# A change to a kernel

A Trainium2 kernel in Tile for eight cores. Each change is traced through the code before it is run; then its result is given, and at the end why.

## The inputs

From the reference program:

~~~python
D_MODEL = 2048
BATCH = 1
SEQ = 512
DEPTH = 1
CHUNK = 64
Q_BLOCK = 128
MIX_WIDTH = D_MODEL
HG_WIDTH = MIX_WIDTH // 2
SB_WIDTH = MIX_WIDTH - HG_WIDTH
HG_HEAD_DIM = 128
HG_HEADS = HG_WIDTH // HG_HEAD_DIM
SB_HEAD_DIM = 128
SB_HEADS = SB_WIDTH // SB_HEAD_DIM
D_FF = -(-(8 * D_MODEL) // (3 * 256)) * 256
IN_COLS = 4 * HG_WIDTH + 3 * SB_WIDTH
IN_SPLITS = (HG_WIDTH, 2 * HG_WIDTH, 3 * HG_WIDTH, 4 * HG_WIDTH,
             4 * HG_WIDTH + SB_WIDTH, 4 * HG_WIDTH + 2 * SB_WIDTH)
N_MOD = 6
EPS = 1e-6
TINY = 1e-30
kernel_name = "hymba_hgrn2_stickbreaking_adaln_trunk"
_drawn_inputs = setup_float32
def setup_float32(seed: int = 0) -> dict:
    key = jax.random.key(0)
    ks = jax.random.split(key, 16)
    f32 = jnp.float32
    def normal(k, shape, scale):
        return jax.random.normal(k, shape, f32) * scale
    def gain(k, shape):
        return 1.0 + 0.02 * jax.random.normal(k, shape, f32)
    return {
        'x': normal(ks[0], (BATCH, SEQ, D_MODEL), 1.0),
        'c': normal(ks[1], (BATCH, D_MODEL), 1.0),
        'norm1_g': gain(ks[2], (DEPTH, D_MODEL)),
        'w_in': normal(ks[3], (DEPTH, D_MODEL, IN_COLS), D_MODEL ** -0.5),
        'hg_lb_logits': normal(ks[4], (DEPTH, HG_WIDTH), 0.5),
        'hg_out_g': gain(ks[5], (DEPTH, HG_WIDTH)),
        'sb_q_g': gain(ks[6], (DEPTH, SB_HEAD_DIM)),
        'sb_k_g': gain(ks[7], (DEPTH, SB_HEAD_DIM)),
        'sb_out_g': gain(ks[8], (DEPTH, SB_WIDTH)),
        'w_out': normal(ks[9], (DEPTH, MIX_WIDTH, D_MODEL), MIX_WIDTH ** -0.5),
        'norm2_g': gain(ks[10], (DEPTH, D_MODEL)),
        'w_ffn_in': normal(ks[11], (DEPTH, D_MODEL, 2 * D_FF), D_MODEL ** -0.5),
        'w_ffn_out': normal(ks[12], (DEPTH, D_FF, D_MODEL), D_FF ** -0.5),
        'w_ada': normal(ks[13], (DEPTH, D_MODEL, N_MOD * D_MODEL), 0.5 * D_MODEL ** -0.5),
        'b_ada': normal(ks[14], (DEPTH, N_MOD * D_MODEL), 0.01),
    }
def setup_float32(seed=0):
    import zlib
    import numpy as np
    out = dict(_drawn_inputs(seed))
    spreads = {}
    factors = {'norm1_g': 8.0,
     'hg_out_g': 8.0,
     'sb_q_g': 8.0,
     'sb_k_g': 8.0,
     'sb_out_g': 8.0,
     'norm2_g': 8.0,
     'b_ada': 4.489}
    for name, (base, spread) in spreads.items():
        noise = np.random.default_rng([zlib.crc32(name.encode()), seed]).standard_normal(out[name].shape)
        drawn = base * np.exp(spread * noise) if base else spread * noise
        out[name] = jnp.asarray(drawn.astype(out[name].dtype))
    for name, factor in factors.items():
        out[name] = (out[name] * factor).astype(out[name].dtype)
    return out
def setup_inputs():
    return {k: jnp.asarray(v).astype(jnp.bfloat16) for k, v in setup_float32(0).items()}
~~~

## The kernel

This version passes the check below. Parts that the changes do not touch are left out, as marked.

~~~python
import numpy as np
import ml_dtypes
import concourse.bass as bass
import concourse.tile as tile
from concourse import mybir
BF = mybir.dt.bfloat16
F32 = mybir.dt.float32
U16 = mybir.dt.uint16
AF = mybir.ActivationFunctionType
OP = mybir.AluOpType
D = 2048
T = 512
FF = 5632
FFC = FF // 8
EPS = 1e-6
LN_TINY = -69.07755278982137
LEVELS = (128, 64, 32, 16, 8, 4, 2, 1)
SMALL = (16, 8, 4, 2, 1, 0)
SYNC = mybir.DependencyInfo(mybir.DependencyClass.Sync, mybir.DependencyReason.DATA)
GROUP = [list(range(8))]
def input_shard_spec():
    return {}
def _constants():
    p = np.arange(128)[:, None]
    q = np.arange(128)[None, :]
    ident = (p == q).astype(np.float32)
    neg_tri = -(p >= q).astype(np.float32)
    neg_mask = np.where(p >= q, -30000.0, 0.0)
    strict = (p < q).astype(np.float32)
    s = np.arange(128)[:, None] % 32
    t = np.arange(32)[None, :]
    lm = []
    for h in SMALL:
        if h == 0:
            lm.append(s == t)
        else:
            lm.append((s // (2 * h) == t // (2 * h)) & (s % (2 * h) < h) & (t % (2 * h) >= h))
    lm = np.concatenate([m.astype(np.float32) for m in lm], axis=1)
    return np.concatenate([ident, neg_tri, neg_mask, strict, lm], axis=1).astype(ml_dtypes.bfloat16)
def kernel(tc, ins, outs):
    nc = tc.nc
    V, S, G, PE, SP = nc.vector, nc.scalar, nc.gpsimd, nc.tensor, nc.sync
    out = outs[0]
    pid = nc.partition_id()
    table = nc.inline_tensor(_constants(), name="ctab")
    from contextlib import ExitStack
    es = ExitStack()
    with es:
        es.enter_context(tc.manual_schedule(engines={mybir.EngineType.PE, mybir.EngineType.SP}))
        P0 = es.enter_context(tc.sbuf_pool(name="p0", bufs=1))
        PA_cm = tc.sbuf_pool(name="pa", bufs=1)
        pa = PA_cm.__enter__()
        PM_cm = tc.sbuf_pool(name="pm", bufs=1)
        PM = PM_cm.__enter__()
        PS = es.enter_context(tc.psum_pool(name="ps", bufs=1))
        BUFS = {"mm": 3, "mx": 4, "acc": 1}
        def ps(shape, dt, tag, name):
            return PS.tile(shape, dt, tag=tag, bufs=BUFS[tag], name=name)
        def after(load, inst):
            tc.add_manual_dep(load.ins, inst.ins.name, SYNC, reason="keep the DMA engines free for the exchange")
        consts = P0.tile([128, 4 * 128 + 192], BF, name="consts")
        ident = consts[:, 0:128]
        neg_tri = consts[:, 128:256]
        neg_mask = consts[:, 256:384]
        strict = consts[:, 384:512]
        lmask = consts[:, 512:704].rearrange("p (l t) -> p l t", l=6)
        ones = P0.tile([128, 128], BF, name="ones")
        neg1 = P0.tile([128, 128], BF, name="neg1")
        onesf = P0.tile([8, 128], F32, name="onesf")
        eps = P0.tile([128, 1], F32, name="eps")
        identf = P0.tile([128, 128], F32, name="identf")
        G.memset(eps[:], EPS)
        G.memset(ones[:], 1.0)
        G.memset(neg1[:], -1.0)
        G.memset(onesf[:], 1.0)
        wout = P0.tile([128, 16, 256], BF, name="wout")
        every_o = P0.tile([128, 2, 8, 512], BF, name="every_o")
        every_x = P0.tile([128, 2, 8, 512], BF, name="every_x")
        every_mod = P0.tile([128, 8, 4], F32, name="every_mod")
        every_sh2 = P0.tile([128, 8, 2], BF, name="every_sh2")
        st_all = P0.tile([8, 2, 256], F32, name="st_all")
        vb = P0.tile([6, 256], BF, name="vb")
        n1rows = P0.tile([2, 128], BF, name="n1rows")
        vrows = P0.tile([6, 128], BF, name="vrows")
        VB = P0.tile([128, 14], F32, name="VB")
        VT = P0.tile([128, 6], F32, name="VT")
        modv = P0.tile([128, 12], F32, name="modv")
        A2 = P0.tile([128, 2], F32, name="A2")
        xoT = P0.tile([128, 2, T], BF, name="xoT")
        xo = P0.tile([128, 4, 256], BF, name="xo")
        g2bc = P0.tile([128, 256], F32, name="g2bc")
        csil = P0.tile([128, 16], BF, name="csil")
        crows = P0.tile([16, 128], BF, name="crows")
        SP.dma_start(out=crows[:], in_=ins["c"][0].rearrange("(a p) -> a p", p=128))
        S.dma_start(out=consts[:], in_=table[:, :])
        S.dma_start(out=vb[:], in_=ins["b_ada"][0].rearrange("(j x) -> j x", j=6)[:, bass.ds(pid * 256, 256)])
        S.dma_start(out=n1rows[:], in_=ins["norm1_g"][0, bass.ds(pid * 256, 256)].rearrange("(a p) -> a p", p=128))
        S.preload_act_table_set("natural_log_exp_and_others")
        cc_cm = tc.collective(
            replica_groups=GROUP,
            shared_outs=[every_mod[:], every_sh2[:], every_o[:], every_x[:], st_all[:]],
            sems=12)
        cc = cc_cm.__enter__()
        MOD, SH2, ST0, OO, XX = 0, 1, 2, 4, 8
        def gather(coll, dst, src, sem, pattern="R p f -> S p R f"):
            coll.remote_dma_broadcast_einops(dst, src, remote_sem=coll.sems[sem], repeat=pattern)
            coll.wait_inc(coll.sems[sem], 16, acquire=[dst])
        xt = [pa.tile([128, D], BF, tag="xt", bufs=4, name=f"xt{tb}") for tb in range(4)]
        w1 = pa.tile([128, 16, 7, 128], BF, name="w1")
        hT = pa.tile([128, 16, T], BF, name="hT")
        w_src = ins["w_in"][0].rearrange("(k p) c -> p k c", p=128)
        order = [1, 0, 5, 4, 2, 6, 3]
        ada_src = ins["w_ada"][0].rearrange("(k p) c -> p k c", p=128)
        ada = {}
        def load_ada(j, pool=pa, tag="ada", bufs=3):
            ada[j] = pool.tile([128, 16, 256], BF, tag=tag, bufs=bufs, name=f"ada{j}")
            return SP.dma_start(out=ada[j][:], in_=ada_src[:, :, bass.ds(pid * 256 + j * D, 256)])
        def load_w(c):
            return SP.dma_start(out=w1[:, :, c, :], in_=w_src[:, :, bass.ds(pid * 128 + order[c] * 1024, 128)])
        for tb in range(4):
            SP.dma_start(out=xt[tb][:], in_=ins["x"][0, tb * 128:(tb + 1) * 128, :])
        load_ada(1)
        load_ada(0)
        load_w(0)
        PTs = []
        for H in range(2):
            t = PM.tile([128, 2, 128], BF, name=f"PT{H}")
            G.memset(t[:], 0.0)
            PTs.append(t)
        pvc = ps([128, 16], BF, "acc", "pvc")
        PE.transpose(pvc[:], crows[:], ident[0:16, 0:16])
        cT = P0.tile([128, 16], F32, name="cT")
        V.tensor_copy(cT[:], pvc[:])
        ce = P0.tile([128, 16], F32, name="ce")
        S.activation(ce[:], cT[:], AF.Exp, scale=-1.0)
        V.tensor_scalar(ce[:], ce[:], 1.0, None, OP.add)
        V.reciprocal(ce[:], ce[:])
        V.tensor_tensor(csil[:], ce[:], cT[:], OP.mult)
        V.tensor_copy(identf[:], ident)
        pv = ps([128, 14], BF, "acc", "pv")
        for i in range(2):
            PE.transpose(pv[:, 6 * i:6 * i + 6], vb[:, i * 128:(i + 1) * 128], ident[0:6, 0:6])
        PE.transpose(pv[:, 12:14], n1rows[:], ident[0:2, 0:2])
        V.tensor_copy(VB[:], pv[:])
        n1g = VB[:, 12:14]
        b_of = lambda j: VB[:, 0:12].rearrange("p (i j) -> p j i", j=6)[:, j, :]
        n2g, hg_g, sb_g, sbk_g = VT[:, 0:2], VT[:, 2:3], VT[:, 3:4], VT[:, 5:6]
        sbq_g = P0.tile([128, 1], F32, name="sbq_g")
        def mod_steps(j, done=None):
            pm = ps([128, 2], F32, "mx", f"pm{j}")
            for i in range(2):
                for k in range(16):
                    PE.matmul(pm[:, i:i + 1], lhsT=ada[j][:, k, i * 128:(i + 1) * 128], rhs=csil[:, k:k + 1],
                              start=k == 0, stop=k == 15)
                    yield
            V.tensor_tensor(modv[:, 2 * j:2 * j + 2], pm[:], b_of(j), OP.add)
            if done:
                done(modv[:, 2 * j:2 * j + 2])
        def mod(j):
            for _ in mod_steps(j):
                pass
            return modv[:, 2 * j:2 * j + 2]
        fillers = []
        def fill(n=2):
            for _ in range(n):
                if not fillers:
                    return
                try:
                    next(fillers[0])
                except StopIteration:
                    fillers.pop(0)
        def flush():
            while fillers:
                fill()
        junk = PM.tile([128, D], BF, name="junk")
        rs = {}
        wrm = ps([128, 512], F32, "acc", "wrm")
        def warm(n):
            for _ in range(n):
                PE.matmul(wrm[:], lhsT=ones[:], rhs=consts[:, 0:512], start=True, stop=True)
        def x_squares(tb):
            ss = PM.tile([128, 1], F32, tag="ss", bufs=4, name=f"ss{tb}")
            if tb % 2 == 0:
                S.activation(junk[:], xt[tb][:], AF.Square, accum_out=ss[:])
            else:
                xv = xt[tb][:].rearrange("p (a f) -> p a f", a=8)
                V.scalar_tensor_tensor(hT[:, 0:8, 256:512] if tb == 1 else hT[:, 8:16, 256:512], xv, 1.0, xv,
                                       OP.mult, OP.mult, accum_out=ss[:])
            rs[tb] = ss
        def x_rstd(tb):
            r = PM.tile([128, 1], F32, tag="rs", bufs=4, name=f"r{tb}")
            S.activation(r[:], rs[tb][:], AF.Ln, bias=eps[:], scale=1.0 / D)
            S.activation(r[:], r[:], AF.Exp, scale=-0.5)
            rs[tb] = r
        def x_scale(tb):
            V.tensor_scalar(xt[tb][:], xt[tb][:], rs[tb][:], None, OP.mult)
        def transposes(H, kg):
            pt = ps([128, 4, 256], BF, "mx", f"pt{H}{kg}")
            for kk in range(4):
                for tb in range(2):
                    PE.transpose(pt[:, kk, tb * 128:(tb + 1) * 128], xt[2 * H + tb][:, (kg * 4 + kk) * 128:(kg * 4 + kk + 1) * 128], ident)
            rs["pt", H, kg] = pt
        def evacuate(H, kg):
            dst = hT[:, kg * 4:kg * 4 + 4, H * 256:(H + 1) * 256]
            if kg % 2 == 0:
                S.activation(dst, rs["pt", H, kg][:], AF.Copy)
            else:
                V.tensor_copy(dst, rs["pt", H, kg][:])
        send_mod = P0.tile([128, 4], F32, name="send_mod")
        ET = mybir.EngineType
# ... lines 211 to 244 left out
        SP.dma_start(out=vrows[0:2, :], in_=ins["norm2_g"][0, bass.ds(pid * 256, 256)].rearrange("(a p) -> a p", p=128))
        SP.dma_start(out=vrows[2:3, :], in_=ins["hg_out_g"][0:1, bass.ds(pid * 128, 128)])
        SP.dma_start(out=vrows[3:4, :], in_=ins["sb_out_g"][0:1, bass.ds(pid * 128, 128)])
        SP.dma_start(out=vrows[4:5, :], in_=ins["sb_q_g"][0:1, :])
        SP.dma_start(out=vrows[5:6, :], in_=ins["sb_k_g"][0:1, :])
        for c in range(4, 7):
            load_w(c)
        SP.dma_start(out=wout[:], in_=ins["w_out"][0].rearrange("(k p) c -> p k c", p=128)[:, :, bass.ds(pid * 256, 256)])
        SP.dma_start(out=xo[:], in_=ins["x"][0].rearrange("(a p) c -> p a c", p=128)[:, :, bass.ds(pid * 256, 256)])
# ... lines 254 to 256 left out
        for k in range(16):
# ... lines 258 to 260 left out
            else:
                V.tensor_scalar(hT[:, k, :], hT[:, k, :], a1, s1, OP.mult, OP.add)
        def proj(p, c, lo, hi, ks=range(16)):
            for k in ks:
                PE.matmul(p, lhsT=w1[:, k, c, :], rhs=hT[:, k, lo:hi], start=k == 0, stop=k == 15)
                fill()
        st = {}
        def silu(dst, p, n, nm):
            a = PM.tile([128, n], F32, tag=f"sa{n}", bufs=1 if n == 512 else 2, name=f"sa{nm}")
            V.tensor_scalar(a[:], p[:], -1.0, 40.0, OP.mult, OP.min)
            S.activation(a[:], a[:], AF.Exp)
            S.activation(a[:], a[:], AF.Ln, bias=1.0)
            S.activation(a[:], a[:], AF.Exp, scale=-1.0)
            V.tensor_tensor(dst, p[:], a[:], OP.mult)
        pf = ps([128, T], F32, "mm", "pf")
        proj(pf[:], 0, 0, T)
        a = PM.tile([128, T], F32, name="fa")
# ... lines 278 to 280 left out
        mn = PM.tile([128, T], F32, name="mn")
        V.tensor_scalar(mn[:], pf[:], LN_TINY, 0.0, OP.max, OP.min)
        kx = PM.tile([128, T], F32, name="kx")
        V.tensor_scalar(kx[:], pf[:], -1.0, 0.0, OP.mult, OP.min)
        b = PM.tile([128, T], F32, name="b")
        for H in range(2):
# ... lines 287 to 289 left out
        kk = PM.tile([128, T], BF, name="kk")
# ... lines 291 to 293 left out
        qa = PM.tile([128, T], BF, name="qa")
        silu(qa[:], pq, T, "q")
        KQ = {}
        for lg in range(2):
            E = PM.tile([128, 4, T], BF, name=f"E{lg}")
            for l2 in range(2):
                Dl = pa.tile([128, 2, T], F32, tag="xt", bufs=4, name=f"D{lg}{l2}")
# ... lines 301 to 317 left out
        e = PM.tile([128, 256], BF, name="eA")
        S.activation(e[:], b[:, 0:256], AF.Exp, bias=b[:, 255:256], scale=-1.0)
        kA = PM.tile([128, 256], BF, name="kA")
        G.tensor_tensor(kA[:], e[:], kk[:, 0:256], OP.mult)
        e = PM.tile([128, 256], BF, name="eB")
        S.activation(e[:], b[:, 256:512], AF.Exp)
        qB = PM.tile([128, 256], BF, name="qB")
        G.tensor_tensor(qB[:], e[:], qa[:, 256:512], OP.mult)
        def hg_scores(H):
            o0 = H * 256
            sc = ps([128, 320], F32, "mx", f"sc{H}")
# ... lines 329 to 337 left out
            sm = ps([128, 6, 2, 32], F32, "mx", f"sm{H}")
# ... lines 339 to 345 left out
            s128 = PM.tile([128, 128], BF, tag="s128", bufs=2, name=f"s128{H}")
            S.activation(s128[:], sc[:, 0:128], AF.Copy)
            PT = PTs[H]
# ... lines 349 to 352 left out
            m = PM.tile([128, 6, 2, 32], BF, tag="m6", bufs=1, name=f"m6{H}")
# ... lines 354 to 360 left out
        def value(tb, mid=None):
            pv2 = ps([128, 256], F32, "mm", f"pvv{tb}")
            for k in range(16):
                PE.matmul(pv2[:], lhsT=hT[:, k, tb * 128:(tb + 1) * 128], rhs=w1[:, k, 4:6, :], start=k == 0, stop=k == 15)
                fill()
                if mid and k in mid:
                    mid[k]()
            v = PM.tile([128, 2, 128], BF, name=f"v{tb}")
            S.activation(v[:], pv2[:].rearrange("p (a d) -> p a d", a=2), AF.Copy)
            st["v", tb] = v
        def norm_sq(po, nm):
            sq = PM.tile([128, 256], BF, tag="hsq", bufs=2, name=f"hsq{nm}")
            S.activation(sq[:], po[:], AF.Square)
            return sq
        def norm_scale(sq, nm):
            pn = ps([128, 256], F32, "mx", f"pn{nm}")
            PE.matmul(pn[:], lhsT=ones[:], rhs=sq[:], start=True, stop=True)
            r = PM.tile([128, 256], F32, tag="hr", bufs=2, name=f"hr{nm}")
            S.activation(r[:], pn[:], AF.Ln, bias=eps[:], scale=1.0 / 128)
            S.activation(r[:], r[:], AF.Exp, scale=-0.5)
            return r
        oS = [PM.tile([128, 2, 256], BF, name=f"oS{H}") for H in range(2)]
        gates = {}
        def send_o(H, m):
            gather(cc, every_o[:, H, :, m * 256:(m + 1) * 256], oS[H][:, m, :], OO + 2 * H + m)
        def hg_carry():
            pc = ps([128, 2, 256], F32, "mx", "pc256")
            for bl in range(2):
                PE.matmul(pc[:, bl, :], lhsT=kA[:, bl * 128:(bl + 1) * 128], rhs=qB[:], start=True, stop=True)
            c256 = PM.tile([128, 2, 256], BF, name="c256")
            S.activation(c256[:], pc[:], AF.Copy)
            st["c256"] = c256
        def hg_av(H):
            po = ps([128, 256], F32, "acc", f"pohg{H}")
            if H == 1:
                for bl in range(2):
                    PE.matmul(po[:], lhsT=st["v", bl][:, 0, :], rhs=st["c256"][:, bl, :], start=bl == 0, stop=True, skip_group_check=True)
            for bl in range(2):
                PE.matmul(po[:, bl * 128:(bl + 1) * 128], lhsT=st["v", 2 * H + bl][:, 0, :], rhs=PTs[H][:, bl, :], start=H == 0, stop=True, skip_group_check=True)
            PE.matmul(po[:, 128:256], lhsT=st["v", 2 * H][:, 0, :], rhs=st["s128", H][:], start=False, stop=True, skip_group_check=True)
            st["hg", H] = po, norm_sq(po, f"hg{H}")
        def hg_out(H):
            po, sq = st["hg", H]
            t = PM.tile([128, 256], F32, tag="hgt", bufs=2, name=f"hgt{H}")
            V.scalar_tensor_tensor(t[:], po[:], hg_g, st["sg", H][:], OP.mult, OP.mult)
            r = norm_scale(sq, f"hg{H}")
            V.tensor_tensor(oS[H][:, 0, :], t[:], r[:], OP.mult)
            send_o(H, 0)
        def gate_g(H):
            pg = ps([128, 256], F32, "mm", f"pg{H}")
            proj(pg[:], 6, H * 256, H * 256 + 256)
            sg = PM.tile([128, 256], F32, name=f"sg{H}")
            silu(sg[:], pg, 256, f"g{H}")
            st["sg", H] = sg
        knT = PM.tile([128, T], BF, name="knT")
        qnT = PM.tile([128, T], BF, name="qnT")
        def kq_proj(H, a):
            if a == 0:
                st["pkq", H] = ps([128, 2, 256], F32, "mm", f"pkq{H}")
            p = st["pkq", H]
            proj(p[:, a, :], 2 + a, H * 256, H * 256 + 256)
            if a == 1:
                sq = PM.tile([128, 2, 256], BF, tag="kqs", bufs=1, name=f"kqs{H}")
                S.activation(sq[:], p[:], AF.Square)
                st["kqs", H] = sq
        def kq_norm(H):
            p = st["pkq", H]
            pn = ps([128, 2, 256], F32, "mx", f"pnkq{H}")
            PE.matmul(pn[:], lhsT=ones[:], rhs=st["kqs", H][:], start=True, stop=True)
            r = PM.tile([128, 2, 256], F32, tag="kqr", bufs=1, name=f"kqr{H}")
            S.activation(r[:], pn[:], AF.Ln, bias=eps[:], scale=1.0 / 128)
            S.activation(r[:], r[:], AF.Exp, scale=-0.5)
            for a, gain, dst in ((0, sbk_g, knT), (1, sbq_g[:], qnT)):
                V.scalar_tensor_tensor(dst[:, H * 256:(H + 1) * 256], p[:, a, :], gain, r[:, a, :], OP.mult, OP.mult)
        def sb_groups(H):
            blocks = [(kb, max(0, kb - 2 * H) * 128) for kb in range(2 * H + 2)]
            res = []
            for i in range(0, len(blocks), 2):
                off, grp = 0, []
                for kb, q0 in blocks[i:i + 2]:
                    grp.append((kb, q0, 256 - q0, off))
                    off += 256 - q0
                res.append((grp, off))
            return res
        def sb_z(H):
            info = []
            for gi, (grp, W) in enumerate(sb_groups(H)):
                pz = ps([128, 512], F32, "mx", f"pz{H}{gi}")
                for kb, q0, n, off in grp:
                    PE.matmul(pz[:, off:off + n], lhsT=knT[:, kb * 128:(kb + 1) * 128], rhs=qnT[:, H * 256 + q0:H * 256 + 256],
                              start=True, stop=True)
                zb = PM.tile([128, 512], BF, tag="zb", bufs=3, name=f"zb{H}{gi}")
                V.tensor_copy(zb[:, 0:W], pz[:, 0:W])
                ab = PM.tile([128, 512], BF, tag="ab", bufs=2, name=f"ab{H}{gi}")
                V.tensor_scalar(ab[:, 0:W].bitcast(U16), zb[:, 0:W].bitcast(U16), 0x7FFF, None, OP.bitwise_and)
                az = PM.tile([128, 512], F32, tag="az", bufs=1, name=f"az{H}{gi}")
                S.activation(az[:, 0:W], ab[:, 0:W], AF.Exp, scale=-1.0)
                L = PM.tile([128, 2, 512], BF, tag="L", bufs=3, name=f"L{H}{gi}")
                S.activation(L[:, 1, 0:W], az[:, 0:W], AF.Ln, bias=1.0)
                V.tensor_scalar(L[:, 0, 0:W], zb[:, 0:W], 0.0, None, OP.max)
                for kb, q0, n, o in grp:
                    if kb >= 2 * H:
                        V.tensor_tensor(L[:, :, o:o + 128], L[:, :, o:o + 128], strict.unsqueeze(1).to_broadcast([128, 2, 128]), OP.mult)
                info.append((zb, L))
            st["z", H] = info
        def sb_weights(H, gi):
            groups, info = sb_groups(H), st["z", H]
            flat = [(kb, q0, n, info[g][1], o) for g, (grp, _) in enumerate(groups) for kb, q0, n, o in grp]
            grp, W = groups[gi]
            zb, L = info[gi]
            px = ps([128, 512], F32, "mx", f"px{H}{gi}")
            for kb, q0, n, o in grp:
                sub = [(px[:, o:o + n], ident, zb[:, o:o + n])]
                if kb >= 2 * H:
                    sub.append((px[:, o:o + 128], ident, neg_mask))
                sub += [(px[:, o:o + n], neg_tri, L[:, a, o:o + n]) for a in range(2)]
                for kb2, q2, n2, L2, o2 in flat:
                    if kb2 > kb:
                        for a in range(2):
                            sub.append((px[:, o + q2 - q0:o + q2 - q0 + n2], neg1[:], L2[:, a, o2:o2 + n2]))
                for i, (d, l, r) in enumerate(sub):
                    PE.matmul(d, lhsT=l, rhs=r, start=i == 0, stop=True, skip_group_check=True)
            A = PM.tile([128, 512], BF, tag="A", bufs=2, name=f"A{H}{gi}")
            S.activation(A[:, 0:W], px[:, 0:W], AF.Exp)
            st["A", H, gi] = A
        def sb_av(H):
            po = ps([128, 256], F32, "mm", f"posb{H}")
            first = True
            groups = sb_groups(H)
            for gi in reversed(range(len(groups))):
                for kb, q0, n, o in groups[gi][0]:
                    PE.matmul(po[:, q0:256], lhsT=st["v", kb][:, 1, :], rhs=st["A", H, gi][:, o:o + n], start=first,
                              stop=True, skip_group_check=True)
                    first = False
            st["sb", H] = po, norm_sq(po, f"sb{H}")
        def sb_out(H):
            po, sq = st["sb", H]
            r = norm_scale(sq, f"sb{H}")
            gates["o", H] = V.scalar_tensor_tensor(oS[H][:, 1, :], po[:], sb_g, r[:], OP.mult, OP.mult)
            send_o(H, 1)
        kq_proj(0, 0)
        kq_proj(0, 1)
        kq_proj(1, 0)
        pvl = ps([128, 6], BF, "mx", "pvl")
        PE.transpose(pvl[:], vrows[:], ident[0:6, 0:6])
        V.tensor_copy(VT[:], pvl[:])
        V.tensor_scalar(sbq_g[:], VT[:, 4:5], 128.0 ** -0.5, None, OP.mult)
        kq_norm(0)
        kq_proj(1, 1)
# ... lines 510 to 520 left out
        def set_A2(sc2):
            V.scalar_tensor_tensor(A2[:], sc2, 1.0, n2g, OP.add, OP.mult)
        def set_sh2(sh2):
            send_sh2 = P0.tile([128, 2], BF, name="send_sh2")
            V.tensor_copy(send_sh2[:], sh2)
            gather(cc, every_sh2[:], send_sh2[:], SH2)
        fillers.append(mod_steps(2))
        value(2, {7: lambda: sb_out(0), 9: lambda: hg_out(0)})
        fillers.append(mod_steps(4, set_A2))
        gate_g(1)
        hg_carry()
        fillers.append(mod_steps(3, set_sh2))
        value(3)
        sb_weights(1, 1)
        hg_av(1)
        sb_weights(1, 0)
        hg_out(1)
        sb_av(1)
        pxo = ps([128, 2, T], BF, "mx", "pxo")
        for i in range(2):
            for tb in range(4):
                PE.transpose(pxo[:, i, tb * 128:(tb + 1) * 128], xo[:, tb, i * 128:(i + 1) * 128], ident)
        V.tensor_copy(xoT[:], pxo[:])
        sb_out(1)
        flush()
        PM_cm.__exit__(None, None, None)
        PA_cm.__exit__(None, None, None)
        PB = es.enter_context(tc.sbuf_pool(name="pb", bufs=1, reuse_waits="tile"))
        wgs = [PB.tile([128, 16, 2, n], BF, name=f"wg{lo}") for lo, n in ((0, 256), (256, 256))]
        wg2 = PB.tile([128, 16, 384], BF, name="wg512")
        x2T = PB.tile([128, 2, T], F32, name="x2T")
        x2tok = PB.tile([128, 4, 256], F32, name="x2tok")
        wo = PB.tile([128, 8, 5, 256], BF, name="wo")
        woh = PB.tile([128, 4, 256], BF, name="woh")
        act_all = PB.tile([128, 5, 8, T], BF, name="act_all")
        acth = PB.tile([128, 8, T], BF, name="acth")
        f_src = ins["w_ffn_in"][0].rearrange("(k p) c -> p k c", p=128)
        def load_wg(n, gu):
            lo = 256 * n
            return SP.dma_start(out=wgs[n][:, :, gu, :], in_=f_src[:, :, bass.ds(pid * FFC + gu * FF + lo, 256)])
        def load_wg2(at, src, n):
            return SP.dma_start(out=wg2[:, :, at:at + n], in_=f_src[:, :, bass.ds(pid * FFC + src, n)])
        after(load_wg(0, 0), gates["o", 0])
        load_wg(0, 1)
        def w_out(H, parts):
            sl = slice(H * 256, (H + 1) * 256)
            if 0 in parts:
                st["x2g", H] = PB.tile([128, 2, 256], BF, name=f"x2g{H}")
                st["x2sq", H] = PB.tile([128, 2, 256], BF, name=f"x2sq{H}")
                st["pw", H] = [ps([128, 256], F32, "mm", f"pw{H}{i}") for i in range(2)]
            for i, m in [(i, m) for i in range(2) for m in parts]:
                pw = st["pw", H][i]
                for R in range(8):
                    PE.matmul(pw[:], lhsT=wout[:, m * 8 + R, i * 128:(i + 1) * 128], rhs=every_o[:, H, R, m * 256:(m + 1) * 256],
                              start=m == 0 and R == 0, stop=m == 1 and R == 7)
                    fill()
                if m == 1:
                    x2g, sq = st["x2g", H], st["x2sq", H]
                    V.scalar_tensor_tensor(x2T[:, i, sl], pw[:], modv[:, 4 + i:5 + i], xoT[:, i, sl], OP.mult, OP.add)
                    gates["x", H] = V.tensor_scalar(x2g[:, i, :], x2T[:, i, sl], A2[:, i:i + 1], None, OP.mult)
                    gather(cc, every_x[:, H, :, i * 256:(i + 1) * 256], x2g[:, i, :], XX + 2 * H + i)
                    S.activation(sq[:, i, :], x2T[:, i, sl], AF.Square)
        def send_stats(H):
            pst = ps([1, 256], F32, "mx", f"pst{H}")
            for i in range(2):
                PE.matmul(pst[:], lhsT=ones[:, 0:1], rhs=st["x2sq", H][:, i, :], start=i == 0, stop=i == 1)
            stv = PB.tile([1, 256], F32, name=f"stv{H}")
            gates["st", H] = S.activation(stv[:], pst[:], AF.Copy)
            gather(cc, st_all[:, H, :], stv[:], ST0 + H, "R p f -> S (R p) f")
        def make_x2tok(tb):
            px2 = ps([128, 256], F32, "mx", f"px2{tb}")
            for i in range(2):
                PE.transpose(px2[:, i * 128:(i + 1) * 128], x2T[:, i, tb * 128:(tb + 1) * 128], identf[:])
            V.tensor_copy(x2tok[:, tb, :], px2[:])
        with tc.manual_schedule(engines={ET.PE, ET.SP, ET.DVE, ET.Activation}):
            w_out(0, (0, 1))
        w_out(1, (0,))
        make_x2tok(0)
        send_stats(0)
        make_x2tok(1)
        flush()
        with tc.manual_schedule(engines={ET.PE, ET.SP, ET.DVE, ET.Activation}):
            w_out(1, (1,))
        def late_loads():
            after(load_wg(1, 0), gates["st", 1])
            load_wg(1, 1)
            load_wg2(0, 512, 192)
            load_wg2(256, FF + 512, 128)
            load_wg2(192, FF + 640, 64)
            o_src = ins["w_ffn_out"][0].rearrange("(r f) c -> r f c", r=8)
            for R in range(8):
                SP.dma_start(out=wo[:, R], in_=o_src[R, 0:640, bass.ds(pid * 256, 256)].rearrange("(i p) c -> p i c", p=128))
            h_src = ins["w_ffn_out"][0].rearrange("(b two f) c -> two f b c", two=2, f=FFC)
            for a2 in range(2):
                SP.dma_start(out=woh[64 * a2:64 * a2 + 64], in_=h_src[a2, 640:704, :, bass.ds(pid * 256, 256)])
        rbc = P0.tile([128, T], F32, name="rbc")
        def row_scale(H):
            prs = ps([128, 256], F32, "acc", f"prs{H}")
            PE.matmul(prs[:], lhsT=onesf[:], rhs=st_all[:, H, :], start=True, stop=True)
            r = rbc[:, H * 256:(H + 1) * 256]
            S.activation(r, prs[:], AF.Ln, bias=eps[:], scale=1.0 / D)
            S.activation(r, r, AF.Exp, scale=-0.5)
        bias = P0.tile([128, 12], F32, name="fbias")
        def ffn_w(i, g):
            if i >= 4:
                lo = 128 if i == 5 else 256 * g
                return lambda k: wg2[:, k, lo:lo + 128]
            wt, o = wgs[i // 2], (i % 2) * 128
            return lambda k: wt[:, k, g, o:o + 128]
        def bias_steps(i):
            n = 2 if i < 5 else 1
            pb = ps([128, 2], F32, "acc", f"pb{i}")
            for g in range(n):
                w = ffn_w(i, g)
                for k in range(16):
                    PE.matmul(pb[:, g:g + 1], lhsT=w(k), rhs=every_sh2[:, k // 2, (k % 2):(k % 2) + 1], start=k == 0, stop=k == 15)
                    yield
            V.tensor_copy(bias[:, 2 * i:2 * i + n], pb[:, 0:n])
        KO = [2 * r for r in range(8)] + [2 * r + 1 for r in range(8)]
        def ffn_half(p, i, g, H, nf=1):
            w = ffn_w(i, g)
            for n, k in enumerate(KO):
                PE.matmul(p[:, H * 256:(H + 1) * 256], lhsT=w(k), rhs=every_x[:, H, k // 2, (k % 2) * 256:(k % 2) * 256 + 256],
                          start=n == 0, stop=n == 15)
                fill(nf)
        def ffn_full(i, g, tag):
            w = ffn_w(i, g)
            p = ps([128, T], F32, tag, f"pf{i}{g}")
            for n, k in enumerate(KO):
                PE.matmul(p[:].rearrange("p (a t) -> p a t", a=2), lhsT=w(k),
                          rhs=every_x[:, :, k // 2, (k % 2) * 256:(k % 2) * 256 + 256], start=n == 0, stop=n == 15)
                fill()
            return p
        pfs = {}
        for i in range(2):
            for g in range(2):
                pfs[i, g] = ps([128, T], F32, "mm" if 2 * i + g < 3 else "mx", f"pf{i}{g}")
                ffn_half(pfs[i, g], i, g, 0)
                if (i, g) == (0, 0):
                    send_stats(1)
                    late_loads()
                if (i, g) == (0, 1):
                    row_scale(0)
                    make_x2tok(2)
                    make_x2tok(3)
        load_ada(5, PB, "adal", 1)
        for i in range(2):
            fillers.append(bias_steps(i))
            for g in range(2):
                ffn_half(pfs[i, g], i, g, 1)
            if i == 0:
                flush()
                row_scale(1)
        flush()
        every_out = every_o[:].rearrange("p a r f -> p (a r f)").rearrange("p (b r c) -> p b r c", b=4, r=8)
        cc_cm.__exit__(None, None, None)
        cc2 = es.enter_context(tc.collective(
            replica_groups=GROUP, shared_outs=[act_all[:], acth[:], every_o[:]], sems=11))
        def ffn_act(i, pgt, pup):
            M = 128 if i < 5 else 64
            g1t = PB.tile([M, T], F32, tag="g1t", bufs=2, name=f"g1t{i}")
            u1t = PB.tile([M, T], F32, tag="u1t", bufs=2, name=f"u1t{i}")
            at = PB.tile([M, T], BF, tag="at", bufs=3, name=f"at{i}")
            V.tensor_tensor(g1t[:], pgt, rbc[0:M, :], OP.mult)
            V.tensor_tensor(u1t[:], pup, rbc[128 - M:, :] if M == 64 else rbc[:], OP.mult)
            S.activation(g1t[:], g1t[:], AF.Silu, bias=bias[0:M, 2 * i:2 * i + 1])
            ub = bias[:, 2 * i + 1:2 * i + 2]
            if M == 64:
                V.tensor_copy(bias[0:64, 11:12], bias[64:128, 10:11])
                ub = bias[0:64, 11:12]
            V.scalar_tensor_tensor(at[:], u1t[:], ub, g1t[:], OP.add, OP.mult)
            gather(cc2, act_all[:, i] if i < 5 else acth[0:64], at[:], i)
        def late_g2():
            g2 = modv[:, 10:12]
            pg2 = ps([128, 256], F32, "acc", "pg2")
            for i in range(2):
                PE.matmul(pg2[:, i * 128:(i + 1) * 128], lhsT=g2[:, i:i + 1].to_broadcast([128, 128]), rhs=identf[:], start=True, stop=True)
            V.tensor_copy(g2bc[:], pg2[:])
        for i in range(2):
            ffn_act(i, pfs[i, 0][:], pfs[i, 1][:])
        for i in (2, 3, 5, 4):
            tag = "mx" if i == 2 else "mm"
            fillers.append(bias_steps(i))
            pgt = ffn_full(i, 0, tag)
            if i == 5:
                flush()
                ffn_act(i, pgt[0:64], pgt[64:128])
                S.dma_start(out=acth[64:128].rearrange("p (b two) t -> p b two t", two=2)[:, :, 0, :],
                            in_=acth[0:64].rearrange("p (b two) t -> p b two t", two=2)[:, :, 1, :])
            else:
                if i == 4:
                    flush()
                    fillers.append(mod_steps(5))
                pup = ffn_full(i, 1, tag)
                flush()
                ffn_act(i, pgt[:], pup[:])
        def ffn_out(py, tb, blocks, lo=0, hi=256):
            for i in blocks:
                for R in range(4 if i == 5 else 8):
                    lh = acth[:, 2 * R, tb * 128:(tb + 1) * 128] if i == 5 else act_all[:, i, R, tb * 128:(tb + 1) * 128]
                    rh = woh[:, R, lo:hi] if i == 5 else wo[:, R, i, lo:hi]
                    PE.matmul(py[:], lhsT=lh, rhs=rh, start=i == 0 and R == 0, stop=i == 4 and R == 7)
        def finish(py, tb, sem, lo=0, hi=256):
            t = PB.tile([128, hi - lo], F32, tag=f"yt{hi - lo}", bufs=2, name=f"yt{tb}{lo}")
            V.tensor_tensor(t[:], py[:], g2bc[:, lo:hi], OP.mult)
            y = PB.tile([128, hi - lo], BF, tag=f"y{hi - lo}", bufs=2, name=f"y{tb}{lo}")
            V.tensor_tensor(y[:], t[:], x2tok[:, tb, lo:hi], OP.add)
            gather(cc2, every_out[:, tb, :, lo:hi], y[:], sem)
            SP.dma_start(out=out[0, tb * 128:(tb + 1) * 128, :].rearrange("p (r c) -> p r c", r=8)[:, :, lo:hi],
                         in_=every_out[:, tb, :, lo:hi])
        pys = [ps([128, 256], F32, "mm", f"py{tb}") for tb in range(2)]
        with tc.manual_schedule(engines={mybir.EngineType.PE, mybir.EngineType.SP, mybir.EngineType.DVE}):
            ffn_out(pys[0], 0, (0, 1, 2, 3, 5))
            late_g2()
# ... lines 735 to 746 left out
~~~

## The check

Each version is built for the chip and then run in the instruction-level simulator with its race detector on. The run must end, and the outputs must be finite and agree with the reference within bounds. A version can fail by a data race, a semaphore race, a deadlock, NaN or inf, wrong values, a read of memory that it has not written, or a refusal by the build. The simulator fills memory that was never written with NaN and refuses most reads of bytes that still belong to an earlier tile. Tile gives a tile its slot at its first write; tiles of one tag take their slots in the order in which the code first writes them, while other ready work may be reordered; a deadlock over slots is found when the kernel is built.

## Change 1, to the kernel above

~~~diff
--- before.py
+++ after.py
@@ -5,6 +5,7 @@
 from concourse import mybir
 BF = mybir.dt.bfloat16
 F32 = mybir.dt.float32
+F16 = mybir.dt.float16
 U16 = mybir.dt.uint16
 AF = mybir.ActivationFunctionType
 OP = mybir.AluOpType
@@ -65,7 +66,11 @@
         strict = consts[:, 384:512]
         lmask = consts[:, 512:704].rearrange("p (l t) -> p l t", l=6)
         ones = P0.tile([128, 128], BF, name="ones")
-        neg1 = P0.tile([128, 128], BF, name="neg1")
+        neg1 = P0.tile([128, 128], F16, name="neg1")
+        half = P0.tile([128, 384], F16, name="half")
+        ident_h, neg_tri_h, neg_mask_h = half[:, 0:128], half[:, 128:256], half[:, 256:384]
+        onecol = P0.tile([128, 1], F32, name="onecol")
+        G.memset(onecol[:], 1.0)
         onesf = P0.tile([8, 128], F32, name="onesf")
         eps = P0.tile([128, 1], F32, name="eps")
         identf = P0.tile([128, 128], F32, name="identf")
@@ -135,8 +140,11 @@
         S.activation(ce[:], cT[:], AF.Exp, scale=-1.0)
         V.tensor_scalar(ce[:], ce[:], 1.0, None, OP.add)
         V.reciprocal(ce[:], ce[:])
+        csilf = P0.tile([128, 16], F32, name="csilf")
         V.tensor_tensor(csil[:], ce[:], cT[:], OP.mult)
+        G.tensor_copy(csilf[:], csil[:])
         V.tensor_copy(identf[:], ident)
+        G.tensor_copy(half[:], consts[:, 0:384])
         pv = ps([128, 14], BF, "acc", "pv")
         for i in range(2):
             PE.transpose(pv[:, 6 * i:6 * i + 6], vb[:, i * 128:(i + 1) * 128], ident[0:6, 0:6])
@@ -146,6 +154,29 @@
         b_of = lambda j: VB[:, 0:12].rearrange("p (i j) -> p j i", j=6)[:, j, :]
         n2g, hg_g, sb_g, sbk_g = VT[:, 0:2], VT[:, 2:3], VT[:, 3:4], VT[:, 5:6]
         sbq_g = P0.tile([128, 1], F32, name="sbq_g")
+        def mod_sum(j, eng, pool, done):
+            if eng is G:
+                prod = pool.tile([128, 4, 256], F32, name=f"prod{j}")
+                acc = pool.tile([128, 256], F32, name=f"acc{j}")
+                for q in range(4):
+                    G.tensor_tensor(prod[:], ada[j][:, 4 * q:4 * q + 4, :], csilf[:, 4 * q:4 * q + 4].unsqueeze(2).to_broadcast([128, 4, 256]), OP.mult)
+                    G.tensor_tensor(prod[:, 0:2], prod[:, 0:2], prod[:, 2:4], OP.add)
+                    if q:
+                        G.tensor_tensor(prod[:, 0], prod[:, 0], prod[:, 1], OP.add)
+                    G.tensor_tensor(acc[:], acc[:] if q else prod[:, 1], prod[:, 0], OP.add)
+            else:
+                acc = pool.tile([128, 256], F32, name=f"acc{j}")
+                eng.tensor_scalar(acc[:], ada[j][:, 0, :], csilf[:, 0:1], None, OP.mult)
+                for k in range(1, 16):
+                    eng.scalar_tensor_tensor(acc[:], ada[j][:, k, :], csilf[:, k:k + 1], acc[:], OP.mult, OP.add)
+            def finish_mod():
+                pm = ps([128, 2], F32, "mx", f"pm{j}")
+                for i in range(2):
+                    PE.matmul(pm[:, i:i + 1], lhsT=acc[:, i * 128:(i + 1) * 128], rhs=onecol[:], start=True, stop=True)
+                V.tensor_tensor(modv[:, 2 * j:2 * j + 2], pm[:], b_of(j), OP.add)
+                if done:
+                    done(modv[:, 2 * j:2 * j + 2])
+            return finish_mod
         def mod_steps(j, done=None):
             pm = ps([128, 2], F32, "mx", f"pm{j}")
             for i in range(2):
@@ -449,18 +480,20 @@
                 for kb, q0, n, off in grp:
                     PE.matmul(pz[:, off:off + n], lhsT=knT[:, kb * 128:(kb + 1) * 128], rhs=qnT[:, H * 256 + q0:H * 256 + 256],
                               start=True, stop=True)
-                zb = PM.tile([128, 512], BF, tag="zb", bufs=3, name=f"zb{H}{gi}")
-                V.tensor_copy(zb[:, 0:W], pz[:, 0:W])
-                ab = PM.tile([128, 512], BF, tag="ab", bufs=2, name=f"ab{H}{gi}")
+                zb = PM.tile([128, 512], F16, tag="zb", bufs=3, name=f"zb{H}{gi}")
+                V.tensor_scalar(zb[:, 0:W], pz[:, 0:W], 60000.0, -60000.0, OP.min, OP.max)
+                ab = PM.tile([128, 512], F16, tag="ab", bufs=2, name=f"ab{H}{gi}")
                 V.tensor_scalar(ab[:, 0:W].bitcast(U16), zb[:, 0:W].bitcast(U16), 0x7FFF, None, OP.bitwise_and)
+                L = PM.tile([128, 512], F16, tag="L", bufs=3, name=f"L{H}{gi}")
+                V.tensor_scalar(L[:, 0:W], zb[:, 0:W], 0.0, None, OP.max)
                 az = PM.tile([128, 512], F32, tag="az", bufs=1, name=f"az{H}{gi}")
                 S.activation(az[:, 0:W], ab[:, 0:W], AF.Exp, scale=-1.0)
-                L = PM.tile([128, 2, 512], BF, tag="L", bufs=3, name=f"L{H}{gi}")
-                S.activation(L[:, 1, 0:W], az[:, 0:W], AF.Ln, bias=1.0)
-                V.tensor_scalar(L[:, 0, 0:W], zb[:, 0:W], 0.0, None, OP.max)
+                sp = PM.tile([128, 512], F16, tag="sp", bufs=2, name=f"sp{H}{gi}")
+                S.activation(sp[:, 0:W], az[:, 0:W], AF.Ln, bias=1.0)
+                V.tensor_tensor(L[:, 0:W], L[:, 0:W], sp[:, 0:W], OP.add)
                 for kb, q0, n, o in grp:
                     if kb >= 2 * H:
-                        V.tensor_tensor(L[:, :, o:o + 128], L[:, :, o:o + 128], strict.unsqueeze(1).to_broadcast([128, 2, 128]), OP.mult)
+                        V.tensor_tensor(L[:, o:o + 128], L[:, o:o + 128], strict, OP.mult)
                 info.append((zb, L))
             st["z", H] = info
         def sb_weights(H, gi):
@@ -470,14 +503,13 @@
             zb, L = info[gi]
             px = ps([128, 512], F32, "mx", f"px{H}{gi}")
             for kb, q0, n, o in grp:
-                sub = [(px[:, o:o + n], ident, zb[:, o:o + n])]
+                sub = [(px[:, o:o + n], ident_h, zb[:, o:o + n])]
                 if kb >= 2 * H:
-                    sub.append((px[:, o:o + 128], ident, neg_mask))
-                sub += [(px[:, o:o + n], neg_tri, L[:, a, o:o + n]) for a in range(2)]
+                    sub.append((px[:, o:o + 128], ident_h, neg_mask_h))
+                sub.append((px[:, o:o + n], neg_tri_h, L[:, o:o + n]))
                 for kb2, q2, n2, L2, o2 in flat:
                     if kb2 > kb:
-                        for a in range(2):
-                            sub.append((px[:, o + q2 - q0:o + q2 - q0 + n2], neg1[:], L2[:, a, o2:o2 + n2]))
+                        sub.append((px[:, o + q2 - q0:o + q2 - q0 + n2], neg1[:], L2[:, o2:o2 + n2]))
                 for i, (d, l, r) in enumerate(sub):
                     PE.matmul(d, lhsT=l, rhs=r, start=i == 0, stop=True, skip_group_check=True)
             A = PM.tile([128, 512], BF, tag="A", bufs=2, name=f"A{H}{gi}")
@@ -529,7 +561,7 @@
         fillers.append(mod_steps(4, set_A2))
         gate_g(1)
         hg_carry()
-        fillers.append(mod_steps(3, set_sh2))
+        finish3 = mod_sum(3, G, PM, set_sh2)
         value(3)
         sb_weights(1, 1)
         hg_av(1)
@@ -543,6 +575,7 @@
         V.tensor_copy(xoT[:], pxo[:])
         sb_out(1)
         flush()
+        finish3()
         PM_cm.__exit__(None, None, None)
         PA_cm.__exit__(None, None, None)
         PB = es.enter_context(tc.sbuf_pool(name="pb", bufs=1, reuse_waits="tile"))
@@ -614,12 +647,27 @@
             for a2 in range(2):
                 SP.dma_start(out=woh[64 * a2:64 * a2 + 64], in_=h_src[a2, 640:704, :, bass.ds(pid * 256, 256)])
         rbc = P0.tile([128, T], F32, name="rbc")
+        sbc = P0.tile([128, T], F32, name="sbc")
+        sh2f = P0.tile([128, 8, 2], F32, name="sh2f")
+        xc = every_o
         def row_scale(H):
             prs = ps([128, 256], F32, "acc", f"prs{H}")
             PE.matmul(prs[:], lhsT=onesf[:], rhs=st_all[:, H, :], start=True, stop=True)
             r = rbc[:, H * 256:(H + 1) * 256]
+            q = sbc[:, H * 256:(H + 1) * 256]
             S.activation(r, prs[:], AF.Ln, bias=eps[:], scale=1.0 / D)
+            S.activation(q, r, AF.Exp, scale=0.5)
             S.activation(r, r, AF.Exp, scale=-0.5)
+        def add_shift():
+            for n, k in enumerate(KO):
+                c = (k % 2) * 256
+                dst, src, s2 = xc[:, :, k // 2, c:c + 256], every_x[:, :, k // 2, c:c + 256], sbc[:].rearrange("p (a t) -> p a t", a=2)
+                if n >= 13:
+                    tmp = PB.tile([128, 2, 256], F32, tag="shift", bufs=1, name=f"shift{k}")
+                    G.tensor_tensor(tmp[:], s2, sh2f[:, k // 2, k % 2:k % 2 + 1].unsqueeze(2).to_broadcast([128, 2, 256]), OP.mult)
+                    G.tensor_tensor(dst, tmp[:], src, OP.add)
+                else:
+                    V.scalar_tensor_tensor(dst, s2, sh2f[:, k // 2, k % 2:k % 2 + 1], src, OP.mult, OP.add)
         bias = P0.tile([128, 12], F32, name="fbias")
         def ffn_w(i, g):
             if i >= 4:
@@ -648,7 +696,7 @@
             p = ps([128, T], F32, tag, f"pf{i}{g}")
             for n, k in enumerate(KO):
                 PE.matmul(p[:].rearrange("p (a t) -> p a t", a=2), lhsT=w(k),
-                          rhs=every_x[:, :, k // 2, (k % 2) * 256:(k % 2) * 256 + 256], start=n == 0, stop=n == 15)
+                          rhs=xc[:, :, k // 2, (k % 2) * 256:(k % 2) * 256 + 256], start=n == 0, stop=n == 15)
                 fill()
             return p
         pfs = {}
@@ -663,19 +711,21 @@
                     row_scale(0)
                     make_x2tok(2)
                     make_x2tok(3)
-        load_ada(5, PB, "adal", 1)
+        ada[5] = wout
+        SP.dma_start(out=wout[:], in_=ada_src[:, :, bass.ds(pid * 256 + 5 * D, 256)])
+        V.tensor_copy(sh2f[:], every_sh2[:])
         for i in range(2):
             fillers.append(bias_steps(i))
             for g in range(2):
                 ffn_half(pfs[i, g], i, g, 1)
-            if i == 0:
-                flush()
-                row_scale(1)
-        flush()
-        every_out = every_o[:].rearrange("p a r f -> p (a r f)").rearrange("p (b r c) -> p b r c", b=4, r=8)
+                if (i, g) == (0, 0):
+                    row_scale(1)
+                    add_shift()
+            flush()
+        every_out = every_x[:].rearrange("p a r f -> p (a r f)").rearrange("p (b r c) -> p b r c", b=4, r=8)
         cc_cm.__exit__(None, None, None)
         cc2 = es.enter_context(tc.collective(
-            replica_groups=GROUP, shared_outs=[act_all[:], acth[:], every_o[:]], sems=11))
+            replica_groups=GROUP, shared_outs=[act_all[:], acth[:], every_x[:]], sems=11))
         def ffn_act(i, pgt, pup):
             M = 128 if i < 5 else 64
             g1t = PB.tile([M, T], F32, tag="g1t", bufs=2, name=f"g1t{i}")
@@ -683,14 +733,15 @@
             at = PB.tile([M, T], BF, tag="at", bufs=3, name=f"at{i}")
             V.tensor_tensor(g1t[:], pgt, rbc[0:M, :], OP.mult)
             V.tensor_tensor(u1t[:], pup, rbc[128 - M:, :] if M == 64 else rbc[:], OP.mult)
-            S.activation(g1t[:], g1t[:], AF.Silu, bias=bias[0:M, 2 * i:2 * i + 1])
-            ub = bias[:, 2 * i + 1:2 * i + 2]
-            if M == 64:
-                V.tensor_copy(bias[0:64, 11:12], bias[64:128, 10:11])
-                ub = bias[0:64, 11:12]
-            V.scalar_tensor_tensor(at[:], u1t[:], ub, g1t[:], OP.add, OP.mult)
+            if i < 2:
+                S.activation(g1t[:], g1t[:], AF.Silu, bias=bias[:, 2 * i:2 * i + 1])
+                V.scalar_tensor_tensor(at[:], u1t[:], bias[:, 2 * i + 1:2 * i + 2], g1t[:], OP.add, OP.mult)
+            else:
+                S.activation(g1t[:], g1t[:], AF.Silu)
+                V.tensor_tensor(at[:], u1t[:], g1t[:], OP.mult)
             gather(cc2, act_all[:, i] if i < 5 else acth[0:64], at[:], i)
         def late_g2():
+            finish5()
             g2 = modv[:, 10:12]
             pg2 = ps([128, 256], F32, "acc", "pg2")
             for i in range(2):
@@ -700,17 +751,13 @@
             ffn_act(i, pfs[i, 0][:], pfs[i, 1][:])
         for i in (2, 3, 5, 4):
             tag = "mx" if i == 2 else "mm"
-            fillers.append(bias_steps(i))
             pgt = ffn_full(i, 0, tag)
             if i == 5:
-                flush()
+                finish5 = mod_sum(5, V, PB, None)
                 ffn_act(i, pgt[0:64], pgt[64:128])
                 S.dma_start(out=acth[64:128].rearrange("p (b two) t -> p b two t", two=2)[:, :, 0, :],
                             in_=acth[0:64].rearrange("p (b two) t -> p b two t", two=2)[:, :, 1, :])
             else:
-                if i == 4:
-                    flush()
-                    fillers.append(mod_steps(5))
                 pup = ffn_full(i, 1, tag)
                 flush()
                 ffn_act(i, pgt[:], pup[:])
@@ -726,8 +773,8 @@
             y = PB.tile([128, hi - lo], BF, tag=f"y{hi - lo}", bufs=2, name=f"y{tb}{lo}")
             V.tensor_tensor(y[:], t[:], x2tok[:, tb, lo:hi], OP.add)
             gather(cc2, every_out[:, tb, :, lo:hi], y[:], sem)
-            SP.dma_start(out=out[0, tb * 128:(tb + 1) * 128, :].rearrange("p (r c) -> p r c", r=8)[:, :, lo:hi],
-                         in_=every_out[:, tb, :, lo:hi])
+            if hi == 256:
+                SP.dma_start(out=out[0, tb * 128:(tb + 1) * 128, :], in_=every_out[:, tb].rearrange("p r c -> p (r c)"))
         pys = [ps([128, 256], F32, "mm", f"py{tb}") for tb in range(2)]
         with tc.manual_schedule(engines={mybir.EngineType.PE, mybir.EngineType.SP, mybir.EngineType.DVE}):
             ffn_out(pys[0], 0, (0, 1, 2, 3, 5))
~~~

### Trace

1. The hunks, in the diff's order.
 - `F16` is added. `neg1` becomes F16. New P0 tiles: `half` (ident, neg_tri, neg_mask in fp16) and `onecol`.
 - `csilf` and `half` are filled by GpSimd copies.
 - `mod_sum` is new: a weighted sum on G or V, then `finish_mod` with two PE matmuls into an "mx" bank.
 - `sb_z` and `sb_weights`: zb, ab, L and a new `sp` in F16; L has one plane instead of two.
 - `mod_steps(3)` becomes `mod_sum(3, G, PM, set_sh2)`, with `finish3()` after `flush()`.
 - `sbc`, `sh2f`, `xc = every_o` and `add_shift` are new; `row_scale` also writes `sbc`.
 - `ffn_full` reads `xc`.
 - `ada[5]` moves into `wout`. In the second `ffn_half` loop, `row_scale(1)` and `add_shift()` move to after (0, 0), and `flush()` comes after both g.
 - `every_out` and cc2 move to `every_x`.
 - `ffn_act` uses bias only for i < 2; the later bias fillers are gone; `finish5` is called in `late_g2`.
 - The output DMA runs only at `hi == 256`.

2. fp16 constants. Who writes `half` before sb_weights reads it? `G.tensor_copy(half[:], consts[:, 0:384])` does, after the consts DMA, SBUF to SBUF, which GpSimd may do. The mask's -30000 fits in fp16. `neg1` is memset under its own name, and `onecol` likewise. Closed.

3. sb_z. Does the sign mask still work? fp16 has its sign in bit 15, so `0x7FFF` gives |z|. `60000.0, OP.min` keeps zb finite. L = max(z,0) + ln(1+exp(-|z|)) is the softplus that the two planes used to sum in PSUM. All three operands of `V.tensor_tensor(L..., sp..., OP.add)` start at partition 0. The strict mask zeroes the sum after the add, as it zeroed each plane before. In sb_weights, both operands of each matmul are now F16. L has bufs=3 and H=1 has two groups (blocks 0,1 and 2,3), so no extra slot is held. Closed.

4. mod_sum(3). By hand: q=0 multiplies k=0..3 into prod, adds prod[2:4] onto prod[0:2], then acc = prod[1] + prod[0]. q=1 folds prod[0] += prod[1], then acc += prod[0]. q=3 is the same, with k=12..15. acc therefore holds the sum over k with partition p still unsummed, and the matmul with `onecol` sums over p: pm[m,i] = sum over p of acc[p, i*128+m]. The shape [128,1] matches pm's column. G touches only SBUF. Each G operation reads the partitions it owns, and Tile adds the semaphores. The load of `ada[3]` is among the omitted lines; the earlier `mod_steps(3)` read the same tile. `finish3()` stands before PM exits. Closed.

5. Space. PM: L goes from 6144 to 3072 bytes, sp adds 2048, prod and acc add 5120, a net growth of 4096 bytes. P0 grows by about 3 KiB (sbc 2048, half 768). The total is not formed here. PB loses `adal` (8192) and gains shift (2048) and acc5 (1024), so it shrinks. No finding from the printed lines.

6. add_shift arithmetic. sbc = exp(0.5 ln(ms+eps)) is 1/r. xc = sh2/r + x, and later r*(xc·W) = r*(x·W) + sh2·W, which matches the bias dropped for i ≥ 2. `dst`, `s2` and `src` are each [128, 2, 256]. `sh2f` is written by `V.tensor_copy(sh2f[:], every_sh2[:])` before the loop. For n=0..12 V does it, for n=13..15 G. The values close.

7. Does add_shift overwrite `every_o` under readers or arrivals? w_out read all four pieces (H, m) after their `wait_inc(..., acquire=[dst])`, so the local writes follow those reads as WAR edges. Does cc2 let peers overwrite `every_x` too early? Its readers are `ffn_half` and add_shift, all traced before cc2 is entered; `ffn_full` now reads `xc`. Closed as far as printed lines go.

8. `wout` as ada[5]: its readers are w_out's matmuls, all issued on PE earlier; the SP load takes a WAR edge on them. `finish5` is bound at i == 5, before `late_g2` calls it. Closed.

9. The moved `row_scale(1)`. Which PSUM slot does it need, and who holds it? `prs = ps([128, 256], F32, "acc", ...)`, and `BUFS` gives "acc" one slot. `bias_steps` also takes `pb = ps([128, 2], F32, "acc", f"pb{i}")`. Trip i=0:
 - `fillers.append(bias_steps(0))`. The list was empty: an earlier `flush()` cleared it and nothing was added since.
 - `ffn_half(pfs[0,0], 0, 0, 1)` has nf=1 and calls `fill(1)` sixteen times. The first call makes pb0 and issues its g=0, k=0 matmul; the sixteenth issues g=0, k=15 and stops at `yield`.
 - For i=0, n=2, so still to come are sixteen g=1 matmuls into pb0 and `V.tensor_copy(bias[:, 0:2], pb[:, 0:2])`.
 - Now (i, g) == (0, 0), so `row_scale(1)` traces the matmul into prs1, whose first write needs the "acc" slot.

10. Can the slot be free by then? pb0 is released only after all its accessors, including the copy into `bias`. That copy needs the g=1 matmuls, which are traced inside `ffn_half(pfs[0,1], 0, 1, 1)`, after prs1's matmul. Could PE take them first? The outer `tc.manual_schedule(engines={PE, SP})` keeps PE in code order. prs1's matmul therefore stands ahead of the g=1 matmuls on PE and waits for a release that depends on them. That is a cycle: prs1 → release of pb0 → bias copy → pb0 g=1 matmuls → PE order → prs1.

11. Did the old order avoid it? Yes: `if i == 0: flush(); row_scale(1)` finished pb0 and its copy before prs1 was created. The new `flush()` stands after both g, too late. At i=1, pb1 follows prs1's readers, which are the two activations after `prs`, so that trip would be fine. The earlier `row_scale(0)` in the first loop runs with no filler in flight. Only the (0, 0) call is caught.

12. Remaining places. The last `finish` calls are in omitted lines, so whether every tb reaches hi == 256 is not shown. `late_g2` calls `finish5()` (an "mx" slot) before pg2 ("acc"); the bias fillers are done by then.

13. Weighing. The slot cycle in steps 9 and 10 rests on printed lines alone: one "acc" slot, PE in code order, and a generator suspended halfway. It depends on no data and no timing. Slots are resolved when the kernel is built, so it is met before any value, race or read could matter. The forecast is a deadlock over the "acc" slot, reported at build.

Verdict before the run: it deadlocks (chance of passing: 4 in 100).

### Result

The version deadlocked.

~~~text
concourse.bass_interp.DeadlockException: Deadlock detected!
Tile prs1_1407 (needed by I-1408, InstMatmult from kernel.py::655) is waiting for a slot of tag 'acc' of pool 'ps' (bufs=1); all of that tag's slots are held by pb0_1375.
If the tiles on a line above must be live at the same time, raise bufs= for their tag or give some of them another tag.
Core 0, ins I-1409, InstActivation from kernel.py::658 deadlocked waiting for instruction I-1408, InstMatmult from kernel.py::655 to complete in instruction I-1409
Core 0, ins I-1410, InstActivation from kernel.py::659 deadlocked waiting for instruction I-1409, InstActivation from kernel.py::658 to complete in instruction I-1410
Core 0, ins I-1411, InstActivation from kernel.py::660 deadlocked waiting for instruction I-1410, InstActivation from kernel.py::659 to complete in instruction I-1411
Core 0, ins I-1411, InstActivation from kernel.py::660 deadlocked waiting for instruction I-1409, InstActivation from kernel.py::658 to complete in instruction I-1411
Core 0, ins I-1412, InstTensorScalarPtr from kernel.py::670 deadlocked waiting for instruction I-1410, InstActivation from kernel.py::659 to complete in instruction I-1412
Core 0, ins I-1413, InstTensorScalarPtr from kernel.py::670 deadlocked waiting for instruction I-1410, InstActivation from kernel.py::659 to complete in instruction I-1413
Core 0, ins I-1417, InstTensorScalarPtr from concourse/ker
~~~

## Trying a fix

Steps 9 and 10 of the trace found this fault. `prs1_1407` is the tile of `row_scale(1)`, its first write is I-1408, and `pb0_1375` is the half-run filler's tile holding the only slot of 'acc' (bufs=1). The later lines follow from I-1408; the last is cut.

~~~diff
--- before.py
+++ after.py
@@ -720,4 +720,5 @@
                 ffn_half(pfs[i, g], i, g, 1)
                 if (i, g) == (0, 0):
+                    flush()
                     row_scale(1)
                     add_shift()
~~~

The added `flush()` traces the sixteen g=1 matmuls and the copy into `bias` before prs1, so pb0 can be released. pb1 comes after prs1's readers, and pg2 has no filler in flight. The weights for g=1 are loaded by `load_wg(0, 1)`, with no wait on prs1. No tile is added. The risk is a second fault behind this one: fp16 rounding, or the output DMA that depends on left-out `finish` calls. Chance of passing: 84 in 100.

The patched version passed the check.

The passing run confirms that closing pb0 before `row_scale(1)` is enough; it was not run on a chip. The patch cures the fault for the check. It gives up interleaving the sixteen g=1 bias matmuls with `ffn_half(pfs[0, 1], ...)`, but keeps the early `add_shift()`. Giving prs the "mx" tag is another place, untested here. The run tests the other hunks only together.

## Why change 1 failed

A slot is released only after its tile's last accessor, and on an engine kept in code order an accessor that stands behind the waiting instruction cannot run first. The rule follows from `manual_schedule` for PE and the one "acc" slot in `BUFS`, and the message bears it out. Before the change, `flush()` directly ahead of `row_scale(1)` protected these lines.

On a chip. The build stops while the instructions are being ordered, so no program exists and nothing reaches a chip.

The trace in hindsight. The forecast was right, and steps 9 and 10 decided it: recounting gives sixteen g=1 matmuls and one copy outstanding. Step 5's stated totals also recount: 4096 bytes of net growth in PM, and 8192 - 2048 - 1024 = 5120 bytes less in PB. Step 11 has a false detail that the verdict does not rest on: it calls "the two activations after `prs`" its readers. Three activations follow in the changed `row_scale`, and `AF.Ln` alone reads `prs`; the other two read `r`. The patched version keeps the other hunks and passes, so the conclusions of steps 3, 4, 6, 7 and 8 hold for the check. The last `finish` calls rest on left-out lines, as step 12 says, and step 5 does not form the space total; the pass settles them for the check alone.

To carry over. When a call that takes a one-slot PSUM tag is moved between the steps of a suspended generator, count how far the generator has run and check whether its tile of that tag has already had its last accessor written. On an engine kept in code order, an unfinished holder of a tag's only slot whose remaining accessors stand behind the new request can never release the slot.
